# A change to a kernel

A Trainium2 kernel in Tile. Each change is traced through the code before it is run; then its result is given, and at the end why.

## The inputs

From the reference program:

~~~python
D_MODEL = 1024
BATCH = 1
SEQ = 256
DEPTH = 2
RNN_WIDTH = 1024
RNN_BLOCKS = 16
RNN_CONV = 4
LRU_C = 8.0
NSA_HEADS = 16
NSA_KV_HEADS = 4
HEAD_DIM = 64
GQA_REP = NSA_HEADS // NSA_KV_HEADS
CMP_BLOCK = 32
CMP_STRIDE = 16
CMP_HIDDEN = 128
SLC_BLOCK = 64
SLC_TOPK = 4
WINDOW = 256
Q_CHUNK = 64
FORCE_BONUS = 1.0e4
ROPE_THETA = 500000.0
ROPE_DIM = HEAD_DIM // 4
SC_WIDTH = D_MODEL
SC_CONV = 3
D_FF = 2816
FFN_CONV = 3
EPS = 1e-6
NEG = -1e30
AB_SPLITS = (RNN_WIDTH, RNN_WIDTH, NSA_HEADS * HEAD_DIM) + (NSA_KV_HEADS * HEAD_DIM,) * 6 + (3 * NSA_HEADS,)
AB_IN = sum(AB_SPLITS)
AB_MIX = RNN_WIDTH + NSA_HEADS * HEAD_DIM
GRID_W = 64
CTX_LEN = 256
MIX_W = D_MODEL
POOL_W = MIX_W // 2
POOL_GROUPS = 4
POOL_WINDOWS = (2, 4, 8, 16)
POOL_GC = POOL_W // POOL_GROUPS
MLA_HEADS = 8
QK_NOPE = 64
QK_ROPE = 32
V_HEAD = 64
Q_LORA = D_MODEL // 4
KV_LORA = D_MODEL // 4
IN_W = POOL_W + Q_LORA + KV_LORA + QK_ROPE
ROPE_AXIS = QK_ROPE // 2
ROPE_BASE = 10000.0
Q_BLOCK = 128
def setup_inputs(seed=0):
    out = dict(first_inputs(seed))
    for name, value in second_inputs(seed + 1).items():
        if name != "x":
            out[name + "_2"] = value
    return out
def setup_inputs(seed=0):
    import zlib
    import numpy as np
    out = dict(_drawn_inputs(seed))
    spreads = {}
    factors = {'norm_ffn_post': 3.023,
     'lru_b_r': 8.0,
     'lru_b_i': 6.581,
     'cmp_pe_k': 8.0,
     'cmp_pe_v': 7.321,
     'sc_conv_b': 5.784,
     'ffn_conv_b': 3.211,
     'ctx_2': 8.0,
     'c_ctx_2': 8.0,
     'ada_b_2': 3.625,
     'pool_scale_2': 50.67,
     'q_norm_2': 8.0,
     'q_up_2': 8.0,
     'kv_norm_2': 8.0,
     'kv_up_2': 5.479,
     'hy_conv_b_2': 8.0,
     'hy_fb1_2': 6.082,
     'hy_fb2_2': 5.454,
     'hy_fb3_2': 3.773,
     'hy_freq_2': 8.0}
    for name, (base, spread) in spreads.items():
        noise = np.random.default_rng([zlib.crc32(name.encode()), seed]).standard_normal(out[name].shape)
        drawn = base * np.exp(spread * noise) if base else spread * noise
        out[name] = __import__('jax').numpy.asarray(drawn.astype(out[name].dtype))
    for name, factor in factors.items():
        out[name] = (out[name] * factor).astype(out[name].dtype)
    return out
~~~

## The kernel

This version passes the check below. Parts that the changes do not touch are left out, as marked.

~~~python
import math
from contextlib import ExitStack
import numpy as np
import concourse.bass as bass
import concourse.bacc as bacc
import concourse.tile as tile
from concourse import mybir
from concourse.bass_utils import run_bass_kernel_spmd
F32 = mybir.dt.float32
F32R = mybir.dt.float32r
BF16 = mybir.dt.bfloat16
I32 = mybir.dt.int32
AF = mybir.ActivationFunctionType
ALU = mybir.AluOpType
AX = mybir.AxisListType
PSUM = bass.MemoryType.PSUM
T = 256
D = 1024
FF = 2816
SLOT = 2048
RING = 4
# ... lines 22 to 27 stand in the diff
    f = np.float32
    k = {}
    t = np.arange(T)
    inv = (500000.0 ** (-np.arange(8) / 8.0)).astype(f)
    ang = (t.astype(f)[:, None] * inv[None, :]).astype(f).astype(np.float64)
    c = np.ones((128, T)); s = np.zeros((128, T)); rot = np.zeros((128, 128))
    for b in (0, 64):
        for i in range(8):
            c[b + i] = c[b + 8 + i] = np.cos(ang[:, i])
            s[b + i] = s[b + 8 + i] = np.sin(ang[:, i])
            rot[b + 8 + i, b + i] = -1.0
            rot[b + i, b + 8 + i] = 1.0
    k["k_rc"], k["k_rs"], k["k_rot"] = c.astype(f), s.astype(f), rot.astype(f)
    sw = np.zeros((128, 128))
    for i in range(128):
        sw[(i + 64) % 128, i] = 1.0
    k["k_swap"] = sw.astype(f)
    k["k_ident"] = np.eye(128, dtype=f)
    k["k_mask"] = np.where(np.arange(128)[None, :] <= np.arange(128)[:, None], 0.0, NEG).astype(f)
    n = np.arange(15)
    ok = (16 * n + 31)[None, :] <= t[:, None]
    k["k_cmask"] = np.where(ok, 0.0, NEG).astype(f)
    k["k_cone"] = ok.astype(f)
    c = np.ones((96, T)); s = np.zeros((96, T)); rot = np.zeros((96, 96))
    inv = (10000.0 ** (-np.arange(0, 16, 2) / 16.0)).astype(f)
    for ax, pos in ((0, t // 64), (1, t % 64)):
        ang = (pos.astype(f)[:, None] * inv[None, :]).astype(f).astype(np.float64)
# ... lines 55 to 62 left out
    for g, win in enumerate((2, 4, 8, 16)):
# ... lines 64 to 75 left out
    Gr = np.cos(ph.T) * np.where(fr == 0, 1.0, 2.0)[:, None] / 512
    Gi = -np.sin(ph.T) * 2.0 / 512
    Gi[0] = alt / 512
    k["k_four"] = np.concatenate([C, S1, Gr, Gi]).astype(f)
    tt = np.linspace(0.0, 1.0, T, dtype=f)[:, None]
    wa = (f(2.0 * math.pi / T) * t.astype(f))[:, None]
    bands = np.linspace(1e-4, 15, 16, dtype=f)[None, :]
    ba = (bands * wa).astype(f).astype(np.float64)
    k["k_z"] = np.ascontiguousarray(np.concatenate([tt, np.cos(ba), -np.sin(ba)], axis=-1).astype(f).T)
    deltas = np.abs(np.linspace(math.log(1e-2) / 1.5, math.log(1e-2) / 0.3, D, dtype=f))
    dec = np.exp((-tt * deltas[None, :]).astype(f).astype(np.float64))
    r = np.zeros((128, 128 + 128 + 64 + 8))
    r[:, 0:128] = np.arange(128)[None, :]
    r[:, 128:256] = np.arange(128)[:, None] < np.arange(128)[None, :]
    r[:, 256:320] = (np.arange(8)[None, :] < np.arange(8)[:, None]).reshape(1, 64)
    r[:, 320:328] = np.arange(8)[None, :]
    k["k_moe"] = r.astype(f)
    k["k_dec"] = dec.astype(f)
    return k
class Op:
    def __init__(self, f=None, h=None, l=None):
        self.f, self.h, self.l = f, h, l
    def v(self, fn):
        if self.f is not None:
            return Op(f=fn(self.f))
        return Op(h=fn(self.h), l=fn(self.l))
class Unit:
# ... lines 103 to 109 stand in the diff
        nc = self.nc
        P = lambda name, bufs, **kw: ctx.enter_context(tc.tile_pool(name=name, bufs=bufs, **kw))
        self.const = P("const", 1)
        self.resid = P("resid", 2)
# ... lines 114 to 120 stand in the diff
        self.rows = D_("rows", 4)
        self.accp = D_("accp", 2)
        self.t8 = D_("t8", 1)
        self.sm = D_("sm", 2)
        self.vecs = D_("vecs", 4)
# ... lines 126 to 132 stand in the diff
        nc.gpsimd.memset(self.eps6, 1e-6)
        self.eps5 = self.const.tile([128, 1], F32, name="eps5")
        nc.gpsimd.memset(self.eps5, 1e-5)
    def nm(self, s):
        self.n += 1
        return f"{s}{self.n}"
    def dma(self, out, src, eng=None):
        if eng is None:
            self.tc.keep_in_program_order(self.nc.sync.dma_start(out, src))
        else:
            eng.dma_start(out, src)
    def cload(self, name, shape, src=None, pool=None, eng=0):
        t = (pool or self.const).tile(shape, F32, name=self.nm(name))
        self.dma(t, self.a[name] if src is None else src, self.nc.scalar if eng == 0 else eng)
        return t
    def ps(self):
        return self.psp.tile([128, 512], F32, tag="ps", name=self.nm("ps"))
    def tn(self, w):
        return self.tiny.tile([128, w], F32, tag=f"tiny{w}", name=self.nm("tiny"))
    def mm(self, out, L, R, start, stop):
        mm = self.nc.tensor.matmul
        if L.f is not None:
            mm(out, L.f, R.f, start=start, stop=stop)
        else:
            mm(out, L.h, R.h, start=start, stop=False)
            mm(out, L.l, R.h, start=False, stop=False)
            mm(out, L.h, R.l, start=False, stop=stop)
    def split(self, src, shape, pool, tag):
        h, l = (pool.tile([128] + shape, F32R, tag=tag + t, name=self.nm(t)) for t in "hl")
        self.nc.scalar.copy(h, src)
        self.nc.vector.tensor_tensor(l, src, h.bitcast(F32), op=ALU.subtract)
        return Op(h=h, l=l)
    def add(self, units, mods=(), lo=0.08, hi=0.85):
        mods, at = list(mods), 0.0
        total = sum(u.weight for u in mods) or 1.0
        for i, u in enumerate(units):
            while mods and i >= len(units) * (lo + (hi - lo) * (at + mods[0].weight / 2) / total):
                at += mods[0].weight
                self.stream.append(mods.pop(0))
            self.stream.append(u)
        self.stream += mods
    def start(self):
        for i, u in enumerate(self.stream):
            if u.run is not None or not u.pieces:
                self.order.append((u, None, True))
# ... lines 178 to 194 stand in the diff
            for ps, src in u.src:
# ... lines 196 to 204 stand in the diff
            u, p, last = self.order[self.ns]
            if u.v is None:
                return
            if u.run is not None:
                self.mods(1)
                continue
            elif p is not None:
                if self.live >= n:
                    return
                view, shape = p
# ... lines 215 to 227 stand in the diff
        self.ahead()
        while self.order[self.nt][0].run is not None:
            self.nt += 1
        assert self.nt < self.ns
        op = self.order[self.nt][1]
        self.order[self.nt] = None
        self.nt += 1
        return op
    def done(self, n=1, ahead=True):
        self.live -= n
        if ahead:
            self.ahead()
    def pieces(self, n):
        for _ in range(n):
            op = self.take()
            yield op
            self.done()
    def raw(self):
        self.ahead()
# ... lines 247 to 255 stand in the diff
        jp, q = jn // 2, n // 128
        view = {"T": lambda v: v.rearrange("p j (q c) -> p j q c", c=128),
                "N": lambda v: v}[how]
        shape = [jp, n] if how == "N" else [jp, q, 128]
        return [Unit(wv[:, j:j + jn, c0:c0 + n], [jn, n], [(lambda v, b=b: view(v[:, b:b + jp, :]), shape) for b in (0, jp)])
                for j in range(0, 8, jn)]
    def rowu(self, w):
        pc = [(lambda v, i=i: v[:, i, :], [D]) for i in range(2)]
        return [Unit(w[:, i:i + 2, :], [2, D], pc) for i in range(0, w.shape[1], 2)]
    def chunk(self, w, c, vecs, fin, bias=None, mul=None, pool=None):
        nc, wv = self.nc, w.rearrange("(j p) n -> p j n", p=128)
        st = {}
# ... lines 268 to 274 stand in the diff
                        sc = self.col(s)[:, j0 + j:j0 + j + 1]
                        if j0 + j == 0:
                            nc.vector.tensor_scalar(acc, v[:, j, :], sc, None, op0=ALU.mult)
                        else:
                            self.last = nc.vector.scalar_tensor_tensor(acc, v[:, j, :], sc, acc, op0=ALU.mult, op1=ALU.add)
                if j0 == 6:
                    if bias is not None:
                        acc = st["acc"][0]
                        nc.gpsimd.tensor_tensor(acc[0:1, :], acc[0:1, :], st["b"], op=ALU.add)
                    self.fin.append(lambda: fin(*st.pop("acc"), *([st["g"]] if bias is not None else [])))
            return go
        def also():
            st["b"] = self.vecs.tile([128, D], F32, tag="brow", name=self.nm("b"), bufs=1)[0:1]
            self.dma(st["b"], bias)
            st["g"] = (pool or self.rows).tile([128, D], F32, tag="row", name=self.nm("G"))
            if mul is not None:
                self.dma(st["g"], self.bcast(mul))
        return [Unit(wv[:, j:j + 2, c * D:(c + 1) * D], [2, D], run=run(j), weight=len(vecs), also=also if j == 6 and bias is not None else None) for j in range(0, 8, 2)]
    def flush(self, keep=0):
        while len(self.fin) > keep:
            self.fin.pop(0)()
    def acc_cols(self, acc, bias, name, fast=False):
        nc = self.nc
        t = self.const.tile([128, 8], F32, name=self.nm(name))
        if fast:
            ps = self.ps()
# ... lines 301 to 312 left out
    def acc_row(self, acc):
        out = []
        for h in range(2):
            ps = self.ps()
            self.nc.tensor.matmul(ps, self.onesb, acc[:, h * 512:h * 512 + 512], start=True, stop=True)
            out.append((slice(h * 512, h * 512 + 512), ps))
# ... lines 319 to 325 left out
    def params(self, *items, func=None, eng=None):
        n = sum(s.shape[0] for it in items for s in it[1:])
        rows = self.vecs.tile([128, 128], F32, tag="prow", name=self.nm("prow"))[:n]
# ... lines 329 to 335 left out
    def col(self, name):
        group, r, n = self.par[name]
        if "cols" not in group:
# ... lines 339 to 341 left out
            if group["func"] is None:
# ... lines 343 to 355 left out
        acc = self.tn(1)
# ... lines 357 to 362 left out
    def transposed(self, x):
        out = []
        for g in range(2):
# ... lines 366 to 369 left out
            out.append(ps)
        return out
    def affine_hT(self, hT, m, banks, A, B):
        nc = self.nc
        ms = slice(m * 128, m * 128 + 128)
        for g, ps in enumerate(banks):
# ... lines 376 to 386 left out
    def rows_T(self, xs, norm=None, post=None):
        banks = []
        for m in range(2):
            if post:
                post(m)
            banks.append(self.transposed(norm(xs[m]) if norm else xs[m]))
# ... lines 393 to 405 left out
    def defer(self, *steps):
        self.later.append(list(steps))
    def step(self):
        for s in list(self.later):
            s.pop(0)()
            if not s:
                self.later.remove(s)
    def drain(self):
        while self.later:
            self.step()
    def proj_T(self, nq, hT, evac):
        pss = [self.ps() for _ in range(nq // 2)]
        jp = 8 // nq
        for k, op in enumerate(self.pieces(nq)):
# ... lines 420 to 425 left out
        for i, ps in enumerate(pss):
            evac(2 * i, 2, ps)
    def proj_N(self, n, hT, pss, ops=4):
        jp = 8 // ops
        for k, op in enumerate(self.pieces(ops)):
# ... lines 431 to 436 left out
    def out_rows(self, acts, pss, first, last, tail=0):
# ... lines 438 to 442 left out
        for i, w in enumerate(self.pieces(n)):
# ... lines 444 to 499 left out
    def end(self, tail):
# ... lines 501 to 533 left out
    def ffn(self, hT, sp, conv, early=None):
        nc = self.nc
        acc = None
        nb = len(FFB)
        S = [{} for _ in FFB]
        def gate(i):
            c0, cn = FFB[i]
            fn = cn // 128
            gs = sp.tile([128, 4, T], F32, tag="gs", name=self.nm("gs"), bufs=2)
            S[i]["g"] = gs
            if conv is not None:
                w = self.col(f"conv{conv}")
                cw, cb = w[:, :66].rearrange("p (k q) -> p k q", k=3), w[:, 66:88]
            def ev(q0, n, ps):
                if conv is None:
# ... lines 549 to 560 left out
        def up(i):
            fn = FFB[i][1] // 128
            gs = S[i]["g"]
            gh = sp.tile([128, 4, T], F32R, tag="gh", name=self.nm("gh"), bufs=2)
            gl = sp.tile([128, 4, T], F32R, tag="gl", name=self.nm("gl"), bufs=2)
# ... lines 566 to 579 left out
        for i in range(1, nb):
# ... lines 581 to 586 left out
            if acc is None:
# ... lines 588 to 591 left out
        self.flush()
# ... lines 593 to 603 left out
    def mixer_c(self, hT, sp):
# ... lines 605 to 626 left out
        for k, ev in enumerate((ev_cg, ev_v, ev_bg)):
            for h in range(2):
                self.proj_T(4, hT, lambda q0, n, ps: ev(h * 4 + q0, n, ps))
        self.flush()
        self.preload(AF.Sqrt)
        acc = self.acc4()
# ... lines 633 to 656 left out
    def ab_setup(self, sp, lp, lru):
        nc, a = self.nc, self.a
        bd = []
        for n in ("lru_w_r", "lru_w_i"):
            t = lp.tile([128, 8, 128], F32, name=self.nm("bd"))
            nc.gpsimd.memset(t, 0.0)
            bd.append(t)
# ... lines 664 to 673 left out
        def third():
            for i, n in enumerate(("cmp_pe_k", "cmp_pe_v")):
                self.dma(perow[16 * i:16 * i + 16, :], a[n][0].rearrange("(a e) d -> a (e d)", e=2))
            for i, n in enumerate(("cmp_wk2", "cmp_wk2", "cmp_wv2")):
# ... lines 678 to 682 left out
    def lru_params(self, sp):
# ... lines 684 to 686 left out
        ab, e, s, s2, r = (sp.tile([128, 8], F32, name=f"sp{i}") for i in range(5))
        nc.vector.scalar_tensor_tensor(ab, lam, -1.0, lam, op0=ALU.mult, op1=ALU.max)
        nc.scalar.activation(e, ab, AF.Exp, scale=-1.0)
# ... lines 690 to 697 left out
        nc.vector.tensor_scalar(ab, lam, -1.0, 0.0, op0=ALU.mult, op1=ALU.max)
        nc.vector.scalar_tensor_tensor(r, r, 2.0, ab, op0=ALU.mult, op1=ALU.add)
# ... lines 700 to 703 left out
    def mixer_ab(self, hT, sp, lru_stack, lp):
# ... lines 705 to 753 left out
        for h in range(2):
            cs = []
            self.proj_T(4, hT, lambda q0, n, ps: cs.append(conv(4 * h + q0, n, ps)))
            lru(h, cs)
        cst = ExitStack()
        cp = cst.enter_context(tc.tile_pool(name=self.nm("cmp"), bufs=1))
# ... lines 760 to 762 left out
        def compress(which, ps):
            kc2 = self.sm.tile([128, 4, T], F32, tag="xn", name=self.nm("kc2"))
            rw = cp.tile([128, 2, T], F32, tag="rw", name=self.nm("rw"), bufs=2)
            hid = cp.tile([128, 60], F32, tag="hid", name=self.nm("hid"), bufs=2)
# ... lines 767 to 782 left out
            def hidden():
# ... lines 784 to 795 left out
                self.freed()
# ... lines 797 to 807 left out
        self.proj_T(4, hT, lambda q0, n, ps: kv.append(compress(q0 // 2, ps)))
# ... lines 809 to 816 left out
        def kpair(br):
            def ev(q0, n, ps):
                raw = cp.tile([128, 2, T], F32, tag="kraw", name=self.nm("kraw"), bufs=2)
                nc.scalar.copy(raw, pairs(ps, 2))
                def swapped():
                    ps = self.ps()
                    nc.tensor.matmul(pairs(ps, 2), swap, kk[0][:, :, br, :], start=True, stop=True)
                    nc.scalar.copy(kk[1][:, :, br, :], pairs(ps, 2))
                self.defer(lambda: self.rope_T(kk[0][:, :, br, :], raw, rot, C, S, 2, T), swapped)
            return ev
        self.proj_T(2, hT, kpair(0))
        pss = [self.ps(), self.ps()]
        self.proj_N(256, hT, pss, 2)
        self.step()
        for m in range(2):
            nc.scalar.copy(vv[:, m, 0, :], pss[m][:, :256])
        self.proj_T(2, hT, kpair(1))
        pss = [self.ps(), self.ps()]
        self.proj_N(304, hT, pss)
        self.step()
        for m in range(2):
            nc.scalar.copy(vv[:, m, 1, :], pss[m][:, :256])
            nc.scalar.activation(gates[:, m, :], pss[m][:, 256:304], AF.Tanh, scale=0.5)
        nc.vector.tensor_scalar(gates, gates, 0.5, 0.5, op0=ALU.mult, op1=ALU.add)
        def ev_gr(q0, n, ps):
            g = self.sm.tile([128, 512], F32, tag="pn", name=self.nm("g"))
            nc.scalar.activation(g, ps, AF.Gelu_apprx_tanh)
            y = hsc[:, q0:q0 + n, :]
            nc.vector.tensor_tensor(y, y, pairs(g, n), op=ALU.mult)
        for h in range(2):
            self.proj_T(4, hT, lambda q0, n, ps: ev_gr(h * 4 + q0, n, ps))
# ... lines 848 to 854 stand in the diff
        acc = self.acc4()
        acts = self.pair_ops(hsc, 8) + self.pair_ops(oT, 8)
        self.out_rows(acts, acc, True, True, TAIL)
        return acc
    def nsa(self, qT, kk, vv, kcmp, vcmp, gates, rot, C, S):
        nc, a = self.nc, self.a
        with self.tc.tile_pool(name=self.nm("nsa"), bufs=1) as ap:
            oT = self.t8.tile([128, 8, T], F32, tag="hTl", name="oT")
            cm = ap.tile([128, 2, 15], F32, name="cm")
            co = ap.tile([128, 2, 15], F32, name="co")
            nc.scalar.dma_start(cm, a["k_cmask"].rearrange("(m p) n -> p m n", p=128))
            nc.scalar.dma_start(co, a["k_cone"].rearrange("(m p) n -> p m n", p=128))
            mkf = self.sm.tile([128, 128], F32, tag="diag", name="mkf", bufs=1)
            nc.scalar.dma_start(mkf, a["k_mask"])
            mk = ap.tile([128, 2, 128], BF16, name="mk")
            idb = ap.tile([128, 128], BF16, name="idb")
            nc.vector.tensor_copy(mk, mkf[:, None, :].to_broadcast([128, 2, 128]))
            nc.vector.tensor_copy(idb, self.ident)
            pc = ap.tile([128, 2, 16, 15], F32, name="pcmp")
            for m in range(2):
                p = pc[:, m]
                mx, sm = self.tn(16), self.tn(16)
                bc = lambda t: t[:, :, None].to_broadcast([128, 16, 15])
                for s in range(2):
                    hp = slice(s * 64, s * 64 + 64)
                    ps = self.ps()
# ... lines 881 to 899 left out
            P, pT, cT, po = {}, {}, {}, {}
# ... lines 901 to 903 left out
            def scores(n):
                i, s, g, k = where(n)
                hp = slice(s * 64, s * 64 + 64)
                for m in range(2):
# ... lines 908 to 912 left out
                    p = ap.tile([128, 2, kn], F32, tag=f"P{m}", name=self.nm("P"), bufs=2)
# ... lines 914 to 922 left out
                    P[n, m] = p
            def transposes(n):
                i, s, g, _ = where(n)
                pt = [self.ps(), self.ps()]
                for m in range(2):
                    p = P.pop((n, m))
# ... lines 929 to 934 left out
                c = ap.tile([16, 256], F32, tag="cT", name=self.nm("cT"), bufs=1)
# ... lines 936 to 940 left out
            def values(n):
# ... lines 942 to 945 left out
                t, c = pT.pop(n), cT.pop(n)
# ... lines 947 to 951 left out
                if s == 1:
                    nc.vector.tensor_copy(oT[:, i, :], po.pop(i)[:, 0:T])
# ... lines 954 to 963 left out
    def mods2(self, l):
# ... lines 965 to 987 left out
        md["units"] = [self.chunk(w, c, both if c < 2 else ["c_2"], fins[c],
                                  *([brow[:, c, :], None, self.keep if l and c == 5 else None] if c in (2, 5) else [])) for c in range(6)]
# ... lines 990 to 1009 left out
    def mla_units(self):
# ... lines 1011 to 1013 left out
        out.append(Unit(a["k_band"].rearrange("g (m p) n -> p (g m) n", p=128), [8, 256]))
        out.append(Unit(a["pool_w_2"][0].rearrange("g c n -> c g n"), [4, 128]))
        out.append(Unit(a["q_up_2"][0].rearrange("(j p) n -> p j n", p=128), [2, 768]))
# ... lines 1017 to 1067 left out
    def ctx_part(self, cx, md):
        def first():
            self.flush()
# ... lines 1071 to 1075 left out
    def pool_mla(self, hT, sp):
# ... lines 1077 to 1083 left out
        ap = att.enter_context(self.tc.tile_pool(name=self.nm("att"), bufs=1))
# ... lines 1085 to 1125 left out
        sc = 96.0 ** -0.5
        P, pT, po = {}, {}, {}
        def scores(h):
            for m in range(2):
                ps = self.ps()
                nc.tensor.matmul(ps, qT[:, h, m * 128:(m + 1) * 128], kT[:, h, :], start=True, stop=True)
                p = ap.tile([128, 512], F32, tag="P", name=self.nm("P"), bufs=4)
                mx, sm = self.tn(1), self.tn(1)
                nc.vector.tensor_reduce(mx, ps, axis=AX.X, op=ALU.max)
                nc.vector.tensor_scalar(mx, mx, -sc, None, op0=ALU.mult)
                nc.scalar.activation(p, ps, AF.Exp, bias=mx, scale=sc, accum_out=sm)
                nc.vector.reciprocal(sm, sm)
                nc.vector.tensor_scalar(p, p, sm, None, op0=ALU.mult)
                P[h, m] = p
        def transposes(h):
            t = self.sm.tile([128, 4, T], F32, tag="xn", name=self.nm("pT"))
            for m in range(2):
                p, pt = P.pop((h, m)), self.ps()
# ... lines 1144 to 1148 left out
        def values(h):
# ... lines 1150 to 1152 left out
            t = pT.pop(h)
            for kt in range(4):
                nc.tensor.matmul(o, vN[:, kt, h * 64:(h + 1) * 64], t[:, kt, :], start=kt == 0, stop=kt == 3)
            if h % 2:
                nc.scalar.copy(yT[:, 4 + h // 2, :], po.pop(h // 2)[:, :T])
# ... lines 1158 to 1166 left out
        for _ in range(4):
            self.freed()
        att.close()
        self.flush()
        self.preload(AF.Sqrt)
        acc = self.acc4()
# ... lines 1173 to 1184 left out
    def hy_setup(self, sp):
# ... lines 1186 to 1191 left out
        for i, n in enumerate(("hy_fb1_2", "hy_fb2_2", "hy_fb3_2", "hy_freq_2")):
# ... lines 1193 to 1196 left out
        w = self.col("hy")
# ... lines 1198 to 1200 left out
        self.hy = w1, fb, z, cw, cb, sk, alt
    def hyena(self, hT, sp):
        nc, a = self.nc, self.a
        w1, fb, z, cw, cb, sk, alt = self.hy
# ... lines 1205 to 1230 left out
        def layer(i):
# ... lines 1232 to 1234 left out
            y = sp.tile([64, T], F32, tag="fy", name=self.nm("fy"), bufs=2)
# ... lines 1236 to 1243 left out
            hid.append(y)
        hs, K, Y, vn = {}, {}, {}, {}
        def taps(h):
            cs = slice(h * 512, h * 512 + 512)
            hs[h] = [self.sm.tile([128, 2, 512], F32, tag="xn", name=self.nm("hs")) for _ in range(2)]
            for m in range(2):
                s, d = hs[h][0][:, m, :], hs[h][1][:, m, :]
                pss = []
                for k in range(2):
# ... lines 1253 to 1255 left out
                    pss.append(ps)
# ... lines 1257 to 1264 left out
            K[h] = k = sp.tile([128, 5, 512], F32, tag="K", name=self.nm("K"))
# ... lines 1266 to 1332 left out
        acc = self.acc4()
# ... lines 1334 to 1336 left out
        for _ in range(3):
            self.freed()
        self.flush()
        self.preload(AF.Sqrt)
        self.out_rows(acts[4:], acc, False, True, TAIL)
        return acc
    def expert_units(self, wg, wu, wd):
        out = []
        for b in range(7):
            c0 = b * 512
            out.append((self.blk(wg, c0, 512, "N") + self.blk(wu, c0, 512, "N"),
                        self.rowu(wd[c0:c0 + 512, :].rearrange("(i p) n -> p i n", p=128))))
        return out
    def moe_units(self, wg, wu, wd, experts):
        bl = [b for e in experts for b in self.expert_units(wg[e], wu[e], wd[e])]
        out = list(bl[0][0])
        for k in range(1, len(bl)):
            out += bl[k][0] + bl[k - 1][1]
        return out + bl[-1][1]
    def moe(self, xs, md, gb, post):
        nc, a, tc = self.nc, self.a, self.tc
        if post:
            for m in range(2):
                post(m)
            self.end(TAIL)
        self.dense.close()
# ... lines 1363 to 1370 stand in the diff
        below = kc[:, 256:320].rearrange("p (e f) -> p e f", e=8)
        tri = one.tile([128, 128], BF16, name="tri")
        oneb = one.tile([128, 128], BF16, name="oneb")
        nc.vector.tensor_copy(tri, kc[:, 128:256])
        nc.vector.memset(oneb, 1.0)
        rw = one.tile([128, 8, 8], F32, name="rw")
        nc.scalar.dma_start(rw, a["router_w_2"][0].rearrange("(j p) e -> p j e", p=128))
        G = md["G_2"]
        acc = one.tile([128, 2, D], F32, name="acc")
        row = [self.rowb(a[n][1, 0], wk, t, bufs=1) for n, t in (("ln_g_2", "yh"), ("ln_b_2", "yl"))]
        def start(m):
            nc.vector.scalar_tensor_tensor(acc[:, m], xs[m], math.sqrt(2.0), row[0], op0=ALU.mult, op1=ALU.mult)
            nc.vector.scalar_tensor_tensor(acc[:, m], row[1], math.sqrt(2.0), acc[:, m], op0=ALU.mult, op1=ALU.add)
        gate = one.tile([128, 2, 8], F32, name="gate")
        pos = one.tile([128, 2, 8], F32, name="pos")
        selb = one.tile([128, 2, 8], BF16, name="selb")
        uT = [f32(wk, [8, 128], "xh") for _ in range(2)]
        for m in range(2):
            for g, ps in enumerate(self.transposed(xs[m])):
                for i in range(4):
                    j = 4 * g + i
                    o, p = uT[m][:, j, :], ps[:, i * 128:(i + 1) * 128]
                    if i % 2:
                        nc.scalar.activation(o, p, AF.Identity, scale=A[:, j:j + 1], bias=B[:, j:j + 1])
                    else:
                        nc.vector.tensor_scalar(o, p, A[:, j:j + 1], B[:, j:j + 1], op0=ALU.mult, op1=ALU.add)
        for m in range(2):
# ... lines 1398 to 1400 left out
            lg, rk, ex = (one.tile([128, 8], F32, tag=t, name=self.nm(t), bufs=2) for t in ("lg", "rk", "ex"))
            nc.vector.tensor_copy(lg, ps[:, 0:8])
            other, own = lg[:, None, :].to_broadcast([128, 8, 8]), lg[:, :, None].to_broadcast([128, 8, 8])
            gt = f32(one, [8, 8], "gt", bufs=2)
            eq = f32(one, [8, 8], "eq", bufs=2)
# ... lines 1406 to 1433 left out
        def overfull():
# ... lines 1435 to 1438 left out
            gt = f32(one, [8, 8], "gt", bufs=2)
# ... lines 1440 to 1457 left out
        def gather(pcol):
            got = {}
            def first():
                S = f32(wk, [2, 128], "S")
                for m in range(2):
                    nc.vector.tensor_scalar(S[:, m, :], slots, pcol(m), None, op0=ALU.is_equal)
# ... lines 1464 to 1482 left out
        def project(xT):
            ps = self.ps()
            for k, op in enumerate(self.pieces(4)):
# ... lines 1486 to 1501 left out
        def down(op, po, b):
            for i, w in enumerate(self.pieces(4)):
                for h in range(2):
                    self.mm(po[h], op.v(lambda t: t[:, i, :]), w.v(lambda t: t[:, sl(h)]), b == 0 and i == 0, b == 6 and i == 3)
        def scatter(po, st, gcol):
            yh = wk.tile([128, D], F32R, tag="yh", name=self.nm("yh"), bufs=1)
            yl = wk.tile([128, D], F32R, tag="yl", name=self.nm("yl"), bufs=1)
# ... lines 1509 to 1521 left out
        def experts(pcols, gcols):
# ... lines 1523 to 1525 left out
            prev = None
            for e in range(len(pcols)):
                po = None
                nxt = None
                for b in range(7):
                    gs = gate_up(g["xT"])
                    if prev:
                        down(*prev[:3])
                        if prev[2] == 6:
                            self.defer(scatter(prev[1], *prev[3:]))
                    if po is None:
                        po = [self.ps(), self.ps()]
                    prev = (hidden_T(gs), po, b, g["st"], gcols[e])
                    if b == 3 and e + 1 < len(pcols):
                        nxt = gather(pcols[e + 1])
                        self.defer(*nxt[1:])
                if nxt:
                    g = nxt[0]
            down(*prev[:3])
            scatter(prev[1], *prev[3:])()
            self.drain()
        wg, wu, wd = a["moe_gate_2"][0], a["moe_up_2"][0], a["moe_down_2"][0]
        self.defer(overfull, lambda: start(0), lambda: start(1))
        rows = [self.rowb(a[n][1, 1], one, n) for n in ("ln_g_2", "ln_b_2")]
        experts([lambda m, e=e: pos[:, m, e:e + 1] for e in range(8)], [lambda m, e=e: gate[:, m, e:e + 1] for e in range(8)])
        n_over = nc.values_load(eki[0:1, 4:5], min_val=0, max_val=3)
        with tc.For_i(0, n_over, 1):
# ... lines 1553 to 1560 stand in the diff
                nc.vector.tensor_copy(posk[:, k], posk[:, k + 1])
                nc.vector.tensor_copy(gatek[:, k], gatek[:, k + 1])
                nc.vector.tensor_copy(eki[:, k:k + 1], eki[:, k + 1:k + 2])
        for m in range(2):
            x = acc[:, m]
            st = self.tiny.tile([128, 2, 6], F32, tag="bn", name=self.nm("bn"))
            for h in range(2):
                nc.vector.bn_stats(st[:, h, :], x[:, sl(h)])
            self.normalize(x, st)
            for r, op in zip(rows, (ALU.mult, ALU.add)):
                nc.vector.tensor_tensor(x, x, r, op=op)
            nc.sync.dma_start(a["out"][0, m * 128:(m + 1) * 128, :], x)
def body(ctx, tc, a, stages):
    K = Kern(ctx, tc, a)
    nc = tc.nc
    has = lambda *n: any(s in stages for s in n)
    md = [None] * 4
    rows = lambda v: v.rearrange({1: "(r p) -> r p", 2: "k (r p) -> (k r) p", 3: "l k (r p) -> (l k r) p"}[len(v.shape)], p=128)
    if has("ab", "ffn0", "sc", "ffn1"):
        md[0], md[1] = K.mods1(0), K.mods1(1)
    if has("mla", "ffn2", "hy", "moe"):
        md[2], md[3] = K.mods2(0), K.mods2(1)
    def params(n):
        names = set(K.par)
        if n == 0:
            if has("mla", "ffn2", "hy", "moe"):
                K.params(("c_2", rows(a["c_2"])), ("c_ctx", rows(a["c_ctx_2"])), func=AF.Silu)
            if has("ffn0"):
                K.params(("conv0", rows(a["ffn_conv_w"][0]), rows(a["ffn_conv_b"][0])))
            if has("sc"):
                K.params(*[(n, rows(a[n][0])) for n in ("sc_conv_w", "sc_conv_b")])
        else:
            if has("ffn1"):
                K.params(("conv1", rows(a["ffn_conv_w"][1]), rows(a["ffn_conv_b"][1])))
            if has("mla", "ffn2", "hy", "moe"):
                K.params(("ada_b", rows(a["ada_b_2"])), ("ln_g", rows(a["ln_g_2"])))
                K.params(("ln_b", rows(a["ln_b_2"])), *[(n, rows(a[n + "_2"][0])) for n in ("q_norm", "kv_norm", "pool_scale") if has("mla")])
            if has("hy"):
                K.params(("hy", *[rows(a[n][0]) for n in ("hy_conv_w_2", "hy_conv_b_2", "hy_skip_2")]))
        names = [n for n in K.par if n not in names]
        K.defer(lambda: [K.col(n) for n in names])
    if md[0]:
        K.params(("c", rows(a["c"])), func=AF.Silu)
    place = {"ab0": [(0, 0), (0, 1)], "ab": [(0, 2), (0, 3), (0, 4)], "ffn0": [(0, 5), (1, 0), (1, 1), (1, 2), (1, 3)],
             "sc": [(1, 4)], "ffn1": [(2, 0), (2, 1), (1, 5), (2, 2)],
             "mla": [(2, 3), (2, 4)], "ffn2": [(2, 5), (3, 0), (3, 1), (3, 2), (3, 3)], "hy": [(3, 4), (3, 5)], "moe": []}
    uses = {"ab": (0, (0, 1, 2)), "ffn0": (0, (3, 4, 5)), "sc": (1, (0, 1, 2)), "ffn1": (1, (3, 4, 5)), "mla": (2, (0, 1, 2)),
            "ffn2": (2, (3, 4, 5)), "hy": (3, (0, 1, 2)), "moe": (3, (3, 4, 5))}
    need = {(l, c) for s, (l, cs) in uses.items() if s in stages for c in cs}
    first = next(s for s in STAGES if s in stages)
    early, seen = [], False
    for s in ["ab0"] + list(STAGES):
        seen = seen or s == first or (s == "ab0" and first == "ab")
        if not seen:
            early += [c for c in place[s] if c in need]
            place[s] = []
    chunks = lambda cs: [u for l, c in cs if (l, c) in need for u in md[l]["units"][c]]
    K.add([], chunks(early + (place["ab0"] if "ab" in stages else [])))
    ctx_early = "ffn1" in stages and "mla" in stages
# ... lines 1620 to 1625 stand in the diff
        more = []
        if s == "ab":
            u, more = K.ab_units()
        elif s == "ffn0":
            u = K.ffn_units(*ffn(0))
        elif s == "sc":
            u = K.sc_units()
        elif s == "ffn1":
            u = K.ffn_units(*ffn(1), K.ctx_units() if ctx_early else [])
        elif s == "mla":
            u, more = K.mla_units()
        elif s == "ffn2":
            u = K.ffn_units(a["ffn_gate_2"][0], a["ffn_up_2"][0], a["ffn_down_2"][0])
        elif s == "hy":
            u = K.hy_units()
        else:
            u = K.moe_units(a["moe_gate_2"][0], a["moe_up_2"][0], a["moe_down_2"][0], range(8))
        k = len(u) + (16 if s == "ab" else 12 if s == "mla" else 0)
# ... lines 1644 to 1649 stand in the diff
        params(1)
    K.ident = K.cload("k_ident", [128, 128])
    K.preload(AF.Silu)
    xs = []
    for m in range(2):
        x = K.resid.tile([128, D], F32, tag="x", name=f"x0_{m}")
        xs.append(x)
        if "ab" in stages:
            K.at[4 + m] = [lambda m=m: K.dma(xs[m], a["x"][0, m * 128:(m + 1) * 128, :])]
        else:
            nc.scalar.dma_start(x, a["x"][0, m * 128:(m + 1) * 128, :])
    K.start()
    if md[0]:
        K.params(*[(n, rows(a[n])) for n in ("mod_b", "norm_mix_pre", "norm_ffn_pre")], eng=nc.scalar)
        K.col("c")
        K.col("mod_b")
    if "ab" not in stages:
        K.drain()
# ... lines 1668 to 1675 stand in the diff
            p(m)
    def enter(md, A, B, norm=None, gb=None):
        if A not in md or B not in md:
            K.ahead(0)
        banks = K.rows_T(xs, norm, post)
        if post:
            K.flush()
        else:
            with tc.issue_after(K.last.ins):
                K.flush()
        A, B = md[A], md[B]
        if gb:
            A, B = K.fold(gb, A, B)
        hT = K.affine2(banks, A, B)
        if post:
            K.end(TAIL)
        return hT
    def affine(l, k):
        rows = K.ln_rows(l, k)
# ... lines 1695 to 1704 stand in the diff
        K.ahead(0)
# ... lines 1706 to 1724 stand in the diff
        for m in range(2):
            t = K.sm.tile([128, D], F32, tag="xn", name=K.nm("ctx"))
            nc.scalar.dma_start(t, a["ctx_2"][0, m * 128:(m + 1) * 128, :])
            cx.append(t)
# ... lines 1729 to 1741 stand in the diff
        for f in K.ctx_part(cx, md[2]):
# ... lines 1743 to 1770 stand in the diff
        K.flush()
        K.drain()
        K.moe(xs, md[3], gb, post)
        return
    done(post)
    if stages[-1] in ("mla", "ffn2", "hy"):
        l, k = {"mla": (0, 0), "ffn2": (0, 1), "hy": (1, 0)}[stages[-1]]
        K.ln_affine(xs, K.ln_rows(l, k))
    K.dense.close()
    for m in range(2):
        nc.sync.dma_start(a["out"][0, m * 128:(m + 1) * 128, :], xs[m])
INPUTS = [
    "x", "c", "mod_w", "mod_b", "norm_mix_pre", "norm_mix_post", "norm_ffn_pre", "norm_ffn_post", "ab_w_in",
    "ab_conv_w", "ab_conv_b", "lru_w_r", "lru_b_r", "lru_w_i", "lru_b_i", "lru_lam", "cmp_pe_k", "cmp_pe_v",
    "cmp_wk1", "cmp_wk2", "cmp_wv1", "cmp_wv2", "ab_w_out", "sc_w_in", "sc_conv_w", "sc_conv_b", "sc_w_out",
    "ffn_w_gate", "ffn_w_up", "ffn_conv_w", "ffn_conv_b", "ffn_w_down", "c_2", "ctx_2", "c_ctx_2", "ada_w_2",
    "ada_b_2", "ln_g_2", "ln_b_2", "mix_in_w_2", "pool_w_2", "pool_scale_2", "q_norm_2", "q_up_2", "kv_norm_2",
    "kv_up_2", "mix_out_w_2", "ffn_gate_2", "ffn_up_2", "ffn_down_2", "hy_in_w_2", "hy_conv_w_2", "hy_conv_b_2",
    "hy_fw1_2", "hy_fb1_2", "hy_fw2_2", "hy_fb2_2", "hy_fw3_2", "hy_fb3_2", "hy_fout_2", "hy_freq_2", "hy_skip_2",
    "hy_out_w_2", "router_w_2", "moe_gate_2", "moe_up_2", "moe_down_2",
]
STAGES = ("ab", "ffn0", "sc", "ffn1", "mla", "ffn2", "hy", "moe")
def kernel(**inputs):
    nc = bacc.Bacc("TRN2", target_bir_lowering=False, num_devices=1)
    arrays = {n: np.ascontiguousarray(inputs[n]) for n in INPUTS}
    arrays.update(shape_constants())
    a = {n: nc.dram_tensor(n, v.shape, mybir.dt.from_np(v.dtype), kind="ExternalInput").ap() for n, v in arrays.items()}
    a["out"] = nc.dram_tensor("out", (1, T, D), F32, kind="ExternalOutput").ap()
    with tile.TileContext(nc) as tc, ExitStack() as ctx:
        body(ctx, tc, a, STAGES)
    r = run_bass_kernel_spmd(nc, [arrays], core_ids=[0])
    return r.results[0]["out"]
~~~

## The check

Each version is built for the chip and then run in the instruction-level simulator with its race detector on. The run must end, and the outputs must be finite and agree with the reference within bounds. A version can fail by a data race, a semaphore race, a deadlock, NaN or inf, wrong values, a read of memory that it has not written, or a refusal by the build. The simulator fills memory that was never written with NaN and refuses most reads of bytes that still belong to an earlier tile. Tile gives a tile its slot at its first write; tiles of one tag take their slots in the order in which the code first writes them, while other ready work may be reordered; a deadlock over slots is found when the kernel is built. The race detector takes semaphore waits and drains, with what follows from them, as order. Queue order serves between TensorE's matmuls and transposes, except in the row-tile case below; on another engine it does not order a compute instruction's write after an earlier compute instruction's read, whatever the distance. It also counts as data races, when nothing orders them, two engines on one PSUM bank and 32-partition quadrant, reads included; two matmuls from different row tiles of one tiling mode into one bank and quadrant; and two Pool instructions in which different Q7 cores both read or both write the same 16 partitions, the cores being counted from each operand's start partition. A wait on an engine's compute instruction covers its earlier compute instructions. Most reads of SBUF or PSUM bytes last written under another tensor's name are refused, padding included.

## Change 1, to the kernel above

~~~diff
--- before.py
+++ after.py
@@ -22,6 +22,7 @@
 AHEAD = 6
 TAIL = 2
 MRING = 4
+WIDE = {}
 FFB = [(512 * i, 512) for i in range(5)] + [(2560, 256)]
 NEG = -1.0e30
 def shape_constants():
@@ -103,7 +104,7 @@
     def __init__(self, src, shape, pieces=(), run=None, weight=1, also=None):
         self.src = src if isinstance(src, list) else [(slice(0, 128), src)]
         self.shape, self.pieces, self.run, self.weight, self.also = shape, pieces, run, weight, also
-        self.v = None
+        self.v = self.home = None
 class Kern:
     def __init__(self, ctx, tc, a):
         self.ctx, self.tc, self.nc, self.a = ctx, tc, tc.nc, a
@@ -114,7 +115,9 @@
         self.tiny = P("tiny", 4)
         self.psp = P("psp", 8, space=PSUM)
         self.keep = P("keep", 1)
-        self.ring = P("ring", RING)
+        self.ring = P("ring", 1)
+        self.free = [(self.ring, f"u{i}") for i in range(RING)]
+        self.more, self.upto, self.out = [], 0, []
         self.spl = P("spl", AHEAD)
         self.dense = ExitStack()
         D_ = lambda name, bufs: self.dense.enter_context(tc.tile_pool(name=name, bufs=bufs))
@@ -126,7 +129,7 @@
         self.n = 0
         self.stream, self.order, self.fin, self.later, self.par = [], [], [], [], {}
         self.at = {}
-        self.nl = self.nf = self.ns = self.nt = self.live = 0
+        self.nl = self.ns = self.nt = self.live = 0
         self.onesb = self.const.tile([128, 128], F32, name="onesb")
         nc.gpsimd.memset(self.onesb, 1.0)
         self.eps6 = self.const.tile([128, 1], F32, name="eps6")
@@ -178,17 +181,23 @@
             else:
                 self.order += [(u, p, k == len(u.pieces) - 1) for k, p in enumerate(u.pieces)]
         self.load()
-    def slot(self):
-        pool = self.ring if (self.nl - self.base) % self.nring < RING else self.mring
-        return pool.tile([128, SLOT], F32, tag="u", name=self.nm("u"))
+    def widen(self, stack, n, upto):
+        pool = stack.enter_context(self.tc.tile_pool(name=self.nm("wide"), bufs=1, reuse_waits="tile"))
+        self.more, self.upto = [(pool, f"v{i}") for i in range(n)], upto
+        self.load()
     def load(self):
-        while self.nl < len(self.stream) and self.nl - self.nf < self.nring:
+        while self.nl < len(self.stream):
+            slots = self.more if self.more and self.nl < self.upto else self.free
+            if not slots:
+                return
             for f in self.at.pop(self.nl, ()):
                 f()
             u = self.stream[self.nl]
             if u.also:
                 u.also()
-            t = self.slot()
+            u.home = (slots, slots.pop(0))
+            pool, tag = u.home[1]
+            t = pool.tile([128, SLOT], F32, tag=tag, name=self.nm("u"))
             v = t[:, :math.prod(u.shape)]
             if len(u.shape) == 2:
                 v = v.rearrange("p (a b) -> p a b", a=u.shape[0])
@@ -196,9 +205,9 @@
                 self.dma(v[ps], src)
             u.v = v
             self.nl += 1
-    nring, base = RING, 0
-    def freed(self):
-        self.nf += 1
+    def freed(self, u=None):
+        slots, slot = (u or self.out.pop(0)).home
+        slots.append(slot)
         self.load()
     def ahead(self, n=AHEAD):
         while self.ns < len(self.order):
@@ -215,13 +224,13 @@
                 self.order[self.ns] = (u, self.split(view(u.v), shape, self.spl, "w"), last)
                 self.live += 1
                 if last:
-                    self.freed()
+                    self.freed(u)
             self.ns += 1
     def mods(self, n):
         while n and self.ns < len(self.order) and self.order[self.ns][0].run is not None and self.order[self.ns][0].v is not None:
             u = self.order[self.ns][0]
             u.run(u.v)
-            self.freed()
+            self.freed(u)
             self.ns += 1
             n -= 1
     def take(self):
@@ -247,9 +256,10 @@
         while self.order[self.nt][0].run is not None:
             self.nt += 1
         assert self.nt < self.ns and self.order[self.nt][1] is None
-        v = self.order[self.nt][0].v
+        u = self.order[self.nt][0]
+        self.out.append(u)
         self.nt += 1
-        return v
+        return u.v
     def blk(self, w, c0, n, how="T"):
         wv = w.rearrange("(j p) n -> p j n", p=128)
         jn = 8 if n <= 256 else 4
@@ -268,7 +278,7 @@
         def run(j0):
             def go(v):
                 if j0 == 0:
-                    self.flush(keep=1)
+                    self.flush(keep=2 - len(vecs))
                     st["acc"] = [self.accp.tile([128, D], F32, tag="acc", name=self.nm("acc")) for _ in vecs]
                 for j in range(2):
                     for s, acc in zip(vecs, st["acc"]):
@@ -848,7 +858,6 @@
         self.drain()
         cst.close()
         lru_stack.close()
-        print('ab cmp closed', tile.free_sbuf_bytes_per_partition(self.tc))
         oT = self.nsa(qT, kk, vv, kcmp, vcmp, gates, rot, C, S)
         self.flush()
         self.preload(AF.Sqrt)
@@ -1363,8 +1372,7 @@
         A, B = self.fold(gb, md["A_2"], md["B_2"])
         P = lambda n, bufs: self.ctx.enter_context(tc.tile_pool(name=n, bufs=bufs, reuse_waits="tile"))
         one, wk = P("mone", 1), P("mwk", 2)
-        self.mring = P("mring", MRING)
-        self.nring, self.base = RING + MRING, self.nl - RING
+        self.widen(self.ctx, MRING, len(self.stream))
         f32 = lambda pool, shape, tag, **kw: pool.tile([128] + shape, F32, tag=tag, name=self.nm(tag), **kw)
         kc = self.cload("k_moe", [128, 328], pool=one)
         slots, eids = kc[:, 0:128], kc[:, 320:328]
@@ -1553,8 +1561,7 @@
             ev = nc.values_load(eki[0:1, 0:1], engines=(mybir.EngineType.SP,), min_val=0, max_val=7)
             dyn = lambda w: [w[bass.ds(ev, 1), :, :].rearrange("o k n -> (o k) n")]
             self.stream = self.moe_units(dyn(wg), dyn(wu), dyn(wd), [0])
-            self.order, self.held, self.nl, self.nf, self.ns, self.nt = [], [], 0, 0, 0, 0
-            self.base = 0
+            self.order, self.nl, self.ns, self.nt, self.upto = [], 0, 0, 0, len(self.stream)
             self.start()
             experts([lambda m: posk[:, 0, m, :]], [lambda m: gatek[:, 0, m, :]])
             for k in range(3):
@@ -1620,6 +1627,7 @@
     if "mla" in stages and not ctx_early:
         K.add(K.ctx_units())
     ffn = lambda i: (a["ffn_w_gate"][i], a["ffn_w_up"][i], a["ffn_w_down"][i])
+    ends = {}
     for s in STAGES:
         if s not in stages:
             continue
@@ -1644,6 +1652,7 @@
         m = chunks(place[s])
         k = round(len(m) * len(u) / k)
         K.add(u, m[:k])
+        ends[s] = max(i for i, v in enumerate(K.stream) if v.run is None) + 1
         K.stream += m[k:] + more
     if "ab" not in stages:
         params(0)
@@ -1668,8 +1677,10 @@
     stack = lambda: ExitStack()
     pool = lambda st, n: st.enter_context(tc.tile_pool(name=n, bufs=1))
     post = None
-    def open_stage():
+    def open_stage(s):
         K.stage = ExitStack()
+        if s in WIDE:
+            K.widen(K.stage, WIDE[s], ends[s])
         return pool(K.stage, K.nm("stage"))
     def done(p):
         for m in range(2):
@@ -1695,10 +1706,9 @@
         K.defer(*[lambda m=m, r=r, op=op: nc.vector.tensor_tensor(xs[m], xs[m], r, op=op)
                   for m in range(2) for r, op in zip(rows, (ALU.mult, ALU.add))])
     if "ab" in stages:
-        sp = open_stage()
+        sp = open_stage("ab")
         lst = stack()
         lp = pool(lst, "lru")
-        print('ab start', tile.free_sbuf_bytes_per_partition(tc))
         hooks = K.ab_setup(sp, lp, [rows(a[n][0]) for n in ("ab_conv_w", "ab_conv_b", "lru_b_r", "lru_b_i", "lru_lam")])
         for i, f in zip((10, 11, 13, 14, 16, 40), hooks + (lambda: params(0), lambda: params(1))):
             K.at[i] = [f]
@@ -1706,19 +1716,19 @@
         hT = enter(md[0], "A_m", "B_m", K.rms)
         acc = K.mixer_ab(hT, sp, lst, lp)
         post = K.post_rms(xs, acc, md[0]["G_m"])
-        print('stage end', tile.free_sbuf_bytes_per_partition(tc)); K.stage.close(); print('closed', tile.free_sbuf_bytes_per_partition(tc))
+        K.stage.close()
     if "ffn0" in stages:
-        sp = open_stage()
+        sp = open_stage("ffn0")
         hT = enter(md[0], "A_f", "B_f", K.rms)
         acc = K.ffn(hT, sp, 0)
         post = K.post_rms(xs, acc, md[0]["G_f"])
-        print('stage end', tile.free_sbuf_bytes_per_partition(tc)); K.stage.close(); print('closed', tile.free_sbuf_bytes_per_partition(tc))
+        K.stage.close()
     if "sc" in stages:
-        sp = open_stage()
+        sp = open_stage("sc")
         hT = enter(md[1], "A_m", "B_m", K.rms)
         acc = K.mixer_c(hT, sp)
         post = K.post_rms(xs, acc, md[1]["G_m"])
-        print('stage end', tile.free_sbuf_bytes_per_partition(tc)); K.stage.close(); print('closed', tile.free_sbuf_bytes_per_partition(tc))
+        K.stage.close()
     mst = stack()
     cx = []
     def context():
@@ -1729,13 +1739,13 @@
     if "mla" in stages:
         K.mla_setup(pool(mst, "mla"))
     if "ffn1" in stages:
-        sp = open_stage()
+        sp = open_stage("ffn1")
         hT = enter(md[1], "A_f", "B_f", K.rms)
         if "mla" in stages:
             context()
         acc = K.ffn(hT, sp, 1, K.ctx_part(cx, md[2]) if "mla" in stages else None)
         post = K.post_rms(xs, acc, md[1]["G_f"])
-        print('stage end', tile.free_sbuf_bytes_per_partition(tc)); K.stage.close(); print('closed', tile.free_sbuf_bytes_per_partition(tc))
+        K.stage.close()
     elif "mla" in stages:
         K.ahead(0)
         context()
@@ -1743,28 +1753,28 @@
             f()
     if "mla" in stages:
         K.drain()
-        sp = open_stage()
+        sp = open_stage("mla")
         hT = enter(md[2], "A_1", "B_1")
         K.k_up(0)
         acc = K.pool_mla(hT, sp)
         post = K.post_ln(xs, acc, md[2]["G_1"])
-        print('stage end', tile.free_sbuf_bytes_per_partition(tc)); K.stage.close(); print('closed', tile.free_sbuf_bytes_per_partition(tc))
+        K.stage.close()
     mst.close()
     if "ffn2" in stages:
-        sp = open_stage()
+        sp = open_stage("ffn2")
         hT = enter(md[2], "A_2", "B_2", None, K.ln_cols(0, 0))
         affine(0, 0)
         acc = K.ffn(hT, sp, None)
         post = K.post_ln(xs, acc, md[2]["G_2"])
-        print('stage end', tile.free_sbuf_bytes_per_partition(tc)); K.stage.close(); print('closed', tile.free_sbuf_bytes_per_partition(tc))
+        K.stage.close()
     if "hy" in stages:
-        sp = open_stage()
+        sp = open_stage("hy")
         K.hy_setup(sp)
         hT = enter(md[3], "A_1", "B_1", None, K.ln_cols(0, 1))
         affine(0, 1)
         acc = K.hyena(hT, sp)
         post = K.post_ln(xs, acc, md[3]["G_1"])
-        print('stage end', tile.free_sbuf_bytes_per_partition(tc)); K.stage.close(); print('closed', tile.free_sbuf_bytes_per_partition(tc))
+        K.stage.close()
     if "moe" in stages:
         gb = K.ln_cols(1, 0)
         K.ahead(0)
~~~

### Trace

1. Hunks in order.
- `WIDE = {}` added.
- `Unit` gains `home`.
- `ring` goes from bufs 4 with tag "u" to bufs 1 with tags u0..u3 held in `free`; `more`, `upto`, `out` added.
- `nf` removed.
- `slot` replaced by `widen`; `load` picks from `more` or `free`; tile [128, 2048] fp32 as before.
- `freed(u)` returns the unit's tag to its list.
- `ahead` and `mods` pass `u`.
- `raw` appends the unit to `out`.
- `chunk`: `flush(keep=2 - len(vecs))`, touching tag "acc" (bufs 2).
- Prints removed.
- `moe`: `mring` replaced by `widen(self.ctx, 4, len(stream))`, tags v0..v3.
- `For_i` body: resets counters, sets `upto`.
- `ends`, `open_stage(s)`: guarded by `if s in WIDE`.

2. Stage widening. `WIDE` is empty, so `K.widen(K.stage, ...)` never runs. `ends[s]` needs one unit with `run is None`; `K.add(u, m[:k])` on the line before supplies them. Before `moe`, `self.more` is empty and `slots` is always `self.free`.

3. Space. Old: one tag, 4 slots of 2048 × 4 = 8192 bytes, 32 KiB. New: 4 tags × 1 slot × 8192 bytes, 32 KiB. The moe pool is 4 × 8 KiB both ways. No growth.

4. Dense ring by hand. `start()` calls `load()`: units 0..3 take u0..u3, `free` is empty, return. `if not slots: return` precedes `self.at.pop`, so hooks fire at the same point as under the old `nl - nf < nring` test. Unit 0 is a mod unit: `u.run(u.v)` then `self.freed(u)` appends u0, and unit 4 takes u0. The number in flight stays 4, as before. Can a new tile land on a tag whose reader is not yet traced? For mod units the reads are all in `u.run(u.v)`, before `freed(u)`. For piece units the last `self.split(view(u.v), ...)` precedes `if last: self.freed(u)`. The earlier tile's accessors are all traced, so its release exists and the new DMA waits for it.

5. Raw units. `raw` does `self.out.append(u)`, and a bare `freed()` pops `self.out.pop(0)`, the oldest raw unit. Does a bare `freed()` always have a raw unit behind it? In the old code every unit had to raise `nf` once, or the ring would shrink or overfill. Piece and mod units free themselves, so bare calls such as `for _ in range(4): self.freed()` in `pool_mla` and `range(3)` in `hyena` count raw units. In `pool_mla` and `hyena` they come in bulk after the use. In `compress`, `self.freed()` sits in `hidden`; the matching `raw()` lines are left out. If a raw unit were released with a later-traced reader, the new tile on that tag would wait for a release behind that reader. The old code had the stricter exposure: a raw unit held a shared slot while later units rotated through the others. The new code reuses only the tag of a unit declared finished, and `pop(0)` follows take order.

6. SP queue order. `dma` keeps sync DMAs in program order. Unit n's DMA waits for the release of the tile last on its tag. That tile's readers depend only on earlier DMAs, since they were traced before `freed`. With the shared tag a DMA could take any released slot; now it waits for one named slot, freed earlier in trace order. All waits point backwards in the trace, so no cycle forms from the ring.

7. Flush change. `len(vecs) == 1` gives keep 1, unchanged. `len(vecs) == 2` (chunks (2,0), (2,1), (3,0), (3,1) if `both` has two names; its definition is left out) gives keep 0. Two new "acc" tiles need both slots of `accp`, so flushing every pending `fin` first traces the readers of the old tiles before the new writes. This moves `fin` earlier by at most one chunk. Are its inputs written? `fin` is appended at `j0 == 6`, after the last accumulate and the bias add; `st["b"]` and `st["g"]` come from `also()`, run at load of that unit. The `fin` bodies are left out; any `self.col` they call refers to `params(1)` at unit 40, within stage ab, well before ffn1. `fin` takes a PSUM tile via `self.ps()` in the middle of a projection, as it already does with keep 1. For (2,0) after (1,4), `mixer_c` has called `self.flush()`, so nothing is pending. For (2,1), keep 0 flushes (2,0)'s `fin` before the two new tiles, where keep 1 left it pending. In ffn, `acc4` holds 4 banks and `proj_T(4)` holds 2, leaving 2 of 8 for `fin`, enough for `acc_row`'s two `self.ps()` calls. The earlier flush relieves slot pressure on "acc".

8. `widen` in `moe`. At entry up to 4 moe units are loaded in u tags. `more = [v0..v3]`, `upto = len(stream)`, and `load()` fills v0..v3 with four more units, `more` is empty. The condition `self.more and self.nl < self.upto` is then false, so `slots = self.free`. When a u unit is freed, `free` has one tag and the next unit takes it. When a v unit is freed, `slots.append(slot)` adds to the same list object as `self.more`, and the next unit takes it. So 8 units stay in flight, matching the old `RING + MRING`. The call now issues DMAs at once; the pool opens after `mone` and `mwk`, where `mring` opened, after `self.dense.close()`.

9. Reuse of freed bytes. v tiles lie on bytes freed by the closed stage pools. The pool keeps `reuse_waits="tile"` as `mring` did, and each v tile is written by `self.dma(v[ps], src)` over its whole view before any split reads it. The four DMAs are now traced before `kc`, `rw` and the transposes. They wait on earlier readers of those bytes, all traced already: `K.stage.close()` precedes the call of `K.moe`. `kc` and `rw` load through the scalar queue, so they do not stand behind these waits in SP's queue. `rowb`'s queue is left out; any wait there is still backward.

10. End of main pass and loop. All moe units are piece units, each freed at its last piece, so at `For_i` both lists hold four tags. The body resets `nl`, `ns`, `nt`, and `start()` loads v tags first, then u tags: 8 units, each tile written by DMA inside the body before its split. At the body's end all tags are back. `self.held` is dropped from the reset; no printed line reads it. `live` is untouched as before. The dynamic index `ev` is loaded on SP, which still issues every weight DMA.

11. Semaphores and PSUM. No explicit wait or increment is added or removed. No new engine operand appears.

12. Weighing. No certain fault is found. The riskiest new access is the early DMA into v0..v3 over freed bytes, closed by `reuse_waits="tile"` and the full write before each read; next is single-slot tag reuse, closed by `freed(u)` following the last traced read. Residual risk lies in unseen raw/freed pairing and `fin` bodies. The forecast is a pass.

Verdict before the run: it passes the check (chance of passing: 82 in 100).

### Result

The version passed the check.

## Why change 1 passed

A near version deadlocked:

~~~text
DeadlockException: Deadlock detected!
Tile acc1115_6959 (needed by I-6961, InstTensorScalarPtr from kernel.py::287) is waiting for a slot of tag 'acc' of pool 'accp' (bufs=2); all of that tag's slots are held by acc1042_6397, acc1043_6398.
Tile u1117_6965 (needed by I-6966, InstDMACopy from kernel.py::144) is waiting for a slot of tag 'u2' of pool 'ring' (bufs=1); all of that tag's slots are held by u1092_6818.
If the tiles on a line above must be live at the same time, raise bufs= for their tag or give some of them another tag.
  line 1809, in kernel: with tile.TileContext(nc) as tc, ExitStack() as ctx:
~~~

From that version to this one:

~~~diff
--- before.py
+++ after.py
@@ -183,5 +183,5 @@
         self.load()
     def widen(self, stack, n, upto):
-        pool = stack.enter_context(self.tc.tile_pool(name=self.nm("wide"), bufs=1))
+        pool = stack.enter_context(self.tc.tile_pool(name=self.nm("wide"), bufs=1, reuse_waits="tile"))
         self.more, self.upto = [(pool, f"v{i}") for i in range(n)], upto
         self.load()
@@ -279,5 +279,5 @@
             def go(v):
                 if j0 == 0:
-                    self.flush(keep=1)
+                    self.flush(keep=2 - len(vecs))
                     st["acc"] = [self.accp.tile([128, D], F32, tag="acc", name=self.nm("acc")) for _ in vecs]
                 for j in range(2):
~~~

The tightest place is tag "acc" in `accp`, bufs 2. A chunk with two `vecs` takes both slots at `j0 == 0`, and its `fin`, the last reader of those tiles, waits in `self.fin`. In the near version `flush(keep=1)` leaves that `fin` pending while the next chunk's accumulate is traced. The message shows it: `acc1115_6959` waits for a slot held by `acc1042_6397` and `acc1043_6398`, consecutive names, likely one two-vector chunk. The pending `fin` is traced only at a later flush. The other differing line, `reuse_waits="tile"`, concerns the pool that `widen` opens, whose tags v0..v3 the message does not name.

The message's second line closes the cycle: `u1117_6965` waits for 'u2', held by `u1092_6818`, likely the unit that the stuck accumulate reads. `freed(u)` returns that tag at once, and `keep_in_program_order` holds later weight DMAs behind it; the `fin` likely needs work or PSUM slots behind those.

The safe rule is that a slot's last reader is traced before the tile that needs the slot; a later reader need not deadlock, but it can close a cycle, as here. `keep=2 - len(vecs)` is 0 for two vectors, so pending `fin`s are traced first; for one vector it stays 1. Why that suffices everywhere is not shown: `place` puts (1,5) after (2,1), and keep 1 there leaves a two-vector `fin` pending unless a flush, such as that of `first` in `ctx_part` or one in lines left out, comes between.

`flush(keep=1)` stands in the earlier passing kernel too. There tag "u" had four shared slots, so the DMA likely took another released slot (not run).

On a chip. No chip run of this version is shown, and a pass in the simulator leaves that open.

The trace in hindsight. Step 6 is false in its reason: a reader traced before `freed` can still wait for an "acc" slot whose last reader is traced later, and the near version, with the same ring code, did deadlock on 'u2'. Step 5's claim that the old code had the stricter exposure is unsupported, since a shared tag lets a DMA take any released slot. Step 7 decided it: keep 0 traces the old "acc" readers before the two new tiles. It treated this as relief of slot pressure and did not see that with single-slot ring tags a pending two-vector `fin` can close a cycle, nor follow the one-vector chunk (1,5) after (2,1); step 12 ranked the v0..v3 DMAs first, while the near version's deadlock names "acc" and 'u2'. Step 6's backward-wait argument holds only where every such `fin` is traced first. Step 5 rested on left-out `raw()` pairing, step 7 on left-out `both`, `fin` bodies and a guessed four banks for `acc4`, step 9 on the unshown meaning of `reuse_waits="tile"`. The pass settles what of this concerns slots at the build, and the rest for the simulator only.

To carry over. When a shared multi-slot tag is split into single-slot tags fed by DMAs kept in program order, check every deferred reader of other small-bufs tags (here `fin` on "acc"): traced after the first write of the tile that needs its slot, it need not deadlock, but it can close a cycle.
